# A change to a kernel

A Trainium2 kernel in Tile for eight cores. Each change is traced through the code before it is run; then its result is given, and at the end why.

## The inputs

From the reference program:

~~~python
D_MODEL = 1024
BATCH = 1
SEQ = 256
DEPTH = 2
N_MIXERS = 3
BLOCK = 128
RMS_EPS = 1e-6
SWA_HEADS = 16
SWA_KV_HEADS = 2
SWA_HEAD_DIM = 64
SWA_WINDOW = 128
REL_BUCKETS = 32
REL_MAX_DIST = 128
SB_HEADS = 16
SB_HEAD_DIM = 64
MLA_HEADS = 16
MLA_NOPE_DIM = 64
MLA_ROPE_DIM = 32
MLA_V_DIM = 64
MLA_Q_RANK = 384
MLA_KV_RANK = 256
ROPE_THETA = 10000.0
FFN_DIM = 2816
N_EXPERTS = 8
TOP_K = 2
EXPERT_DIM = 3584
kernel_name = 'hybrid_swa_stickbreak_mla_moe_trunk'
_drawn_inputs = setup_float32
def setup_float32(seed: int = 0) -> dict:
    key = jax.random.key(0)
    ks = jax.random.split(key, 24)
    f32 = jnp.float32
    nA, nB, nC = _n_layers_of(0), _n_layers_of(1), _n_layers_of(2)
    n_dense, n_moe = len(range(0, DEPTH, 2)), len(range(1, DEPTH, 2))
    def w(k, shape, fan_in):
        return jax.random.normal(k, shape, f32) * (fan_in ** -0.5)
    def gain(k, shape):
        return 1.0 + 0.02 * jax.random.normal(k, shape, f32)
    qkv_a = (SWA_HEADS + 2 * SWA_KV_HEADS) * SWA_HEAD_DIM
    mla_down = MLA_Q_RANK + MLA_KV_RANK + MLA_ROPE_DIM
    return {
        'x': jax.random.normal(ks[0], (BATCH, SEQ, D_MODEL), f32),
        'rel_bias': 0.5 * jax.random.normal(ks[1], (REL_BUCKETS, SWA_HEADS), f32),
        'attn_norm': gain(ks[2], (DEPTH, D_MODEL)),
        'ffn_norm': gain(ks[3], (DEPTH, D_MODEL)),
        'final_norm': gain(ks[4], (D_MODEL,)),
        'swa_w_qkv': w(ks[5], (nA, D_MODEL, qkv_a), D_MODEL),
        'swa_b_qkv': 0.02 * jax.random.normal(ks[6], (nA, qkv_a), f32),
        'swa_sinks': 0.5 * jax.random.normal(ks[7], (nA, SWA_HEADS), f32),
        'swa_w_o': w(ks[8], (nA, SWA_HEADS * SWA_HEAD_DIM, D_MODEL), SWA_HEADS * SWA_HEAD_DIM),
        'sb_w_qkv': w(ks[9], (nB, D_MODEL, 3 * SB_HEADS * SB_HEAD_DIM), D_MODEL),
        'sb_w_o': w(ks[10], (nB, SB_HEADS * SB_HEAD_DIM, D_MODEL), SB_HEADS * SB_HEAD_DIM),
        'mla_w_down': w(ks[11], (nC, D_MODEL, mla_down), D_MODEL),
        'mla_q_norm': gain(ks[12], (nC, MLA_Q_RANK)),
        'mla_w_uq': w(ks[13], (nC, MLA_Q_RANK, MLA_HEADS * (MLA_NOPE_DIM + MLA_ROPE_DIM)), MLA_Q_RANK),
        'mla_kv_norm': gain(ks[14], (nC, MLA_KV_RANK)),
        'mla_w_ukv': w(ks[15], (nC, MLA_KV_RANK, MLA_HEADS * (MLA_NOPE_DIM + MLA_V_DIM)), MLA_KV_RANK),
        'mla_w_o': w(ks[16], (nC, MLA_HEADS * MLA_V_DIM, D_MODEL), MLA_HEADS * MLA_V_DIM),
        'ffn_w_gate': w(ks[17], (n_dense, D_MODEL, FFN_DIM), D_MODEL),
        'ffn_w_up': w(ks[18], (n_dense, D_MODEL, FFN_DIM), D_MODEL),
        'ffn_w_down': w(ks[19], (n_dense, FFN_DIM, D_MODEL), FFN_DIM),
        'moe_router': w(ks[20], (n_moe, D_MODEL, N_EXPERTS), D_MODEL),
        'moe_w_gate': w(ks[21], (n_moe, N_EXPERTS, D_MODEL, EXPERT_DIM), D_MODEL),
        'moe_w_up': w(ks[22], (n_moe, N_EXPERTS, D_MODEL, EXPERT_DIM), D_MODEL),
        'moe_w_down': w(ks[23], (n_moe, N_EXPERTS, EXPERT_DIM, D_MODEL), EXPERT_DIM),
    }
def setup_float32(seed=0):
    import zlib
    import numpy as np
    out = dict(_drawn_inputs(seed))
    spreads = {}
    factors = {'final_norm': 2.872, 'swa_sinks': 5.349}
    for name, (base, spread) in spreads.items():
        noise = np.random.default_rng([zlib.crc32(name.encode()), seed]).standard_normal(out[name].shape)
        drawn = base * np.exp(spread * noise) if base else spread * noise
        out[name] = __import__('jax').numpy.asarray(drawn.astype(out[name].dtype))
    for name, factor in factors.items():
        out[name] = (out[name] * factor).astype(out[name].dtype)
    return out
def setup_inputs():
    return {k: jnp.asarray(v).astype(jnp.bfloat16) for k, v in setup_float32(0).items()}
~~~

## The kernel

This version passes the check below. Parts that the changes do not touch are left out, as marked.

~~~python
import math
from contextlib import ExitStack
import ml_dtypes
import numpy as np
import concourse.bass as bass
from concourse import mybir
from concourse.dve_ops import TENSOR_MUL_SAT
A = ("core_a", "core_b", "hbm")
BF = mybir.dt.bfloat16
F32 = mybir.dt.float32
F16 = mybir.dt.float16
F32R = mybir.dt.float32r
I32 = mybir.dt.int32
ALU = mybir.AluOpType
ACTF = mybir.ActivationFunctionType
AX = mybir.AxisListType
NEG = -1.0e30
EPS = 1e-6
NW = 15
BIG = 3.38e38
LNEXP = "natural_log_exp_and_others"
NAG = 6
def input_shard_spec():
    return {
        "rel_bias": (None, A),
        "ffn_norm": (None, A),
# ... lines 27 to 31 left out
        "ffn_w_down": (None, A, None),
        "moe_router": (None, A, None),
        "moe_w_gate": (None, A, None, None),
        "moe_w_up": (None, A, None, None),
        "moe_w_down": (None, A, None, None),
    }
def _bucket(d):
    if d < 16:
        return d
    v = np.float32(np.log(np.float32(d) / np.float32(16)) / np.float32(math.log(8.0)) * np.float32(16))
    return min(16 + int(v), 31)
def _tables():
    bf = ml_dtypes.bfloat16
    r = np.arange(128)
    ident = np.eye(128)
    rev = np.eye(128)[::-1]
    gt = np.where(r[None, :] > r[:, None], 0.0, NEG)
    c1 = np.concatenate([rev, gt], axis=1).astype(bf)
    same = (r[:, None] // 64 == r[None, :] // 64) & (r[:, None] % 16 == r[None, :] % 16)
    pick = np.zeros((128, 2, 64))
    for half in range(2):
        pick[r, half, (r // 32) * 16 + r % 16] = (r // 16) % 2 == half
    fold = np.zeros((128, 16))
    fold[r, r % 16] = 1.0
    c2 = np.concatenate([same / 1024.0, pick.reshape(128, 128), fold], axis=1).astype(bf)
    e = np.zeros((32, 256))
    for j in range(256):
        e[_bucket((127 - j) % 128), j] = 1.0
    oh = np.eye(8)
    return ident.astype(bf), c1, c2, e.astype(bf), oh.astype(bf)
def kernel(tc, ins, outs):
    nc = tc.nc
    out = outs[0]
    groups = [list(range(8))]
    id_np, c1_np, c2_np, e_np, oh_np = _tables()
    id_d = nc.inline_tensor(id_np, name="id_tab")
    c1_d = nc.inline_tensor(c1_np, name="c1_tab")
    c2_d = nc.inline_tensor(c2_np, name="c2_tab")
    e_d = nc.inline_tensor(e_np, name="e_tab")
    oh_d = nc.inline_tensor(oh_np, name="oh_tab")
    pid = nc.sync.partition_id()
    pidg = nc.gpsimd.partition_id()
    pidt = nc.tensor.partition_id()
    with ExitStack() as stack:
        sb = stack.enter_context(tc.sbuf_pool(name="sb", bufs=1))
        psp = stack.enter_context(tc.psum_pool(name="ps", bufs=5))
        wpool = stack.enter_context(tc.sbuf_pool(name="wpool", bufs=NW))
        def T(shape, dt, name, **k):
            return sb.tile(shape, dt, name=name, **k)
        F = T
        def W():
            return wpool.tile([128, 4096], BF, name="wch", tag="wch")
        def after(inst, trig):
            tc.add_manual_dep(inst.ins, trig.ins.name,
                              mybir.DependencyInfo(mybir.DependencyClass.Sync, mybir.DependencyReason.DATA))
        def AG(name, dt=BF):
            return sb.tile([128, 8, 256], dt, name=name, tag="ag", bufs=NAG)
        def view(ch, off, a, b):
            return ch[:, off:off + a * b].rearrange("p (a b) -> p a b", a=a)
        def PS(shape=(128, 512), dt=F32, name="bank"):
            return psp.tile(list(shape), dt, name=name, tag="bank")
        def PS2():
            return psp.tile([128, 2, 512], F32, name="two", tag="two", bufs=1)
        def order(later, earlier):
            tc.add_manual_dep(later.ins, earlier.ins.name,
                              mybir.DependencyInfo(mybir.DependencyClass.NoSync, mybir.DependencyReason.DATA))
        pe_last = [None]
        def MM(*a, **k):
            pe_last[0] = nc.tensor.matmul(*a, **k)
            return pe_last[0]
        def TR(*a, **k):
            pe_last[0] = nc.tensor.transpose(*a, **k)
            return pe_last[0]
        def warm(count):
            behind = pe_last[0]
            bank = psp.tile([128, 512], F32, name="idle", tag="idle", bufs=1)
            for _ in range(count):
                m = nc.tensor.matmul(bank[:].rearrange("p (a j) -> p a j", a=4), lhsT=ones[:],
                                     rhs=ones[:].unsqueeze(1).to_broadcast([128, 4, 128]), start=True, stop=True)
                if behind is not None:
                    order(m, behind)
                behind = m
            pe_last[0] = behind
        def load_lnexp(behind):
            t = nc.scalar.preload_act_table_set(LNEXP)
            order(t, behind)
            return t
        stack.enter_context(tc.manual_schedule(
            engines={mybir.EngineType.PE, mybir.EngineType.Activation, mybir.EngineType.DVE, mybir.EngineType.SP}))
        x = ins["x"][0]
        ones = T([128, 128], BF, "ones")
# ... lines 123 to 135 left out
        for n in range(2):
            nc.sync.dma_start(out=xt[n][:], in_=x[n * 128:(n + 1) * 128, :])
        nc.scalar.preload_act_table_set(LNEXP)
        c1 = T([128, 256], BF, "c1")
        nc.sync.dma_start(out=c1[:], in_=c1_d[:, :])
        rev, gt = c1[:, 0:128], c1[:, 128:256]
        wqkv = ins["swa_w_qkv"][0].rearrange("(k p) f -> p k f", p=128)
        ch0, ch1, ch2, ch3, ch4 = W(), W(), W(), W(), W()
        wq = view(ch0, 0, 8, 128)
        wkv = ch0[:, 1024:2048].rearrange("p (k j d) -> p k j d", k=8, j=2)
        kvh = pid // 4
        wo = view(ch1, 0, 8, 128)
        nc.sync.dma_start(out=wo, in_=ins["swa_w_o"][0].rearrange("(p k) f -> p k f", k=8))
        nc.sync.dma_start(out=wq, in_=wqkv[:, :, bass.ds(pid * 128, 128)])
        for j in range(2):
            nc.sync.dma_start(out=wkv[:, :, j, :], in_=wqkv[:, :, bass.ds(kvh * 64 + 1024 + j * 128, 64)])
        stg0 = F([8, 128], BF, "stg0")
        stga = F([2, 128], BF, "stga")
        stg = F([3, 128], BF, "stg")
        bvt = F([128, 64], BF, "bvt")
        sinkb = F([128, 2], BF, "sinkb")
        b = ins["swa_b_qkv"][0]
        kvg = pidg // 4
        nc.gpsimd.dma_start(out=stg0[:], in_=ins["attn_norm"][0].rearrange("(k p) -> k p", p=128))
        def row(t, i, ap, lo=0, hi=128):
            nc.gpsimd.dma_start(out=t[i:i + 1, lo:hi], in_=ap.rearrange("(o p) -> o p", o=1))
        row(stga, 0, b[bass.ds(pidg * 128, 128)])
        row(stga, 1, b[bass.ds(kvg * 64 + 1024, 64)], 0, 64)
        row(stga, 1, b[bass.ds(kvg * 64 + 1024, 64)], 64, 128)
        nc.gpsimd.dma_start(out=sinkb[:], in_=ins["swa_sinks"][0].partition_broadcast(128))
        nc.gpsimd.dma_start(out=bvt[:], in_=b[bass.ds(kvg * 64 + 1152, 64)].partition_broadcast(128))
        row(stg, 0, ins["ffn_norm"][0])
        row(stg, 1, ins["attn_norm"][1, bass.ds(pidg * 128, 128)])
        row(stg, 2, ins["ffn_norm"][1])
        wg, wu = view(ch2, 0, 8, 352), view(ch3, 0, 8, 352)
        wd = view(ch4, 0, 3, 1024)
        c2 = T([128, 272], BF, "c2")
        up_t = T([128, 128], BF, "up")
        le_t = T([128, 128], BF, "le")
        lneg_t = T([128, 128], BF, "lneg")
        iota_t = T([128, 256], BF, "iota")
        fold = T([128, 240], BF, "fold")
        pick = T([128, 2, 192], BF, "pick")
        gf1b = T([128, 128], BF, "gf1b")
        upper, le, lneg, iota1 = up_t[:], le_t[:], lneg_t[:], iota_t[:]
        wsb = ch1[:, 1024:4096].rearrange("p (t r d) -> p t r d", t=3, r=8)
        wo2 = view(ch2, 2816, 8, 128)
        wdr = ins["ffn_w_down"][0]
        wsbr = ins["sb_w_qkv"][0].rearrange("(k p) f -> p k f", p=128)
        def front_loads_a():
            nc.sync.dma_start(out=wg, in_=ins["ffn_w_gate"][0].rearrange("(k p) f -> p k f", p=128))
            nc.sync.dma_start(out=wu, in_=ins["ffn_w_up"][0].rearrange("(k p) f -> p k f", p=128))
        def load_wsb(j, half, gate=None):
            ks = slice(half * 4, half * 4 + 4)
            d = nc.sync.dma_start(out=wsb[:, j, ks], in_=wsbr[:, ks, bass.ds(pid * 128 + j * 1024, 128)])
            if gate is not None:
                after(d, gate)
        def front_loads_b():
            nc.sync.dma_start(out=wd[:, 0:2, :], in_=wdr[0:256].rearrange("(t p) d -> p t d", p=128))
            nc.sync.dma_start(out=wd[0:96, 2, :], in_=wdr[256:352])
            nc.sync.dma_start(out=wo2, in_=ins["sb_w_o"][0].rearrange("(p k) f -> p k f", k=8))
            for i in range(3):
                load_wsb(i // 2, i % 2)
        def load_c2(gate):
            d = nc.sync.dma_start(out=c2[:], in_=c2_d[:, :])
            after(d, gate)
        negones = F([128, 128], BF, "negones")
# ... lines 203 to 206 left out
        nc.vector.tensor_copy(ident16[:], ident)
        warm(8)
        pg = PS()
        MM(pg[0:2, 0:256], lhsT=relb[:], rhs=et[:], start=True, stop=True)
        gs = F([2, 256], BF, "gs")
        nc.vector.tensor_copy(gs[:], pg[0:2, 0:256])
        hk = F([128, 2, 128], BF, "hk")
        for h in range(2):
            src = gs[h:h + 1, 0:128]
            nc.sync.dma_start(out=hk[:, h, :], in_=bass.AP(src.tensor, src.offset, [list(src.ap[0]), [1, 128], [1, 128]]))
        front_loads_a()
        front_loads_b()
        routb = T([128, 8], BF, "routb")
        ohp = T([128, 8], BF, "ohp")
        gfin = T([128, 256], BF, "gfin")
        fn = ins["final_norm"][:]
        def late_loads():
            nc.gpsimd.dma_start(out=routb[:], in_=ins["moe_router"][0])
            nc.gpsimd.dma_start(out=ohp[:], in_=oh_d[bass.ds(pidg, 1), :].squeeze(0).partition_broadcast(128))
            for n in range(2):
                nc.gpsimd.dma_start(out=gfin[n * 64:(n + 1) * 64], in_=bass.AP(fn.tensor, fn.offset, [[256, 4], [0, 16], [1, 256]]))
        ones8 = onesf[0:8, :]
        v0 = F([128, 2, 384], F16, "v0")
        v1 = F([128, 2, 384], F16, "v1")
        nc.gpsimd.memset(v0[:], 0.0)
        nc.gpsimd.memset(v1[:], 0.0)
        nc.gpsimd.memset(fold[:], 0.0)
        nc.gpsimd.memset(pick[:], 0.0)
        late_loads()
        mgr = ins["moe_w_gate"][0, 0].rearrange("(k p) f -> p k f", p=128)
        mur = ins["moe_w_up"][0, 0].rearrange("(k p) f -> p k f", p=128)
        mdr = ins["moe_w_down"][0, 0].rearrange("(t p) d -> p t d", p=128)
        mchunks, mch, nquart = [], [], [0]
        def prefetch(count, gate=None):
            end = min(nquart[0] + count, 88)
            while nquart[0] < end:
                i, q = divmod(nquart[0], 4)
                if q == 0:
                    mch.append(W())
                    mchunks.append(view(mch[i], 0, 8, 512) if i < 14 else view(mch[i], 0, 14, 256))
                n = 2 if q % 2 == 0 and end - nquart[0] >= 2 else 1
                nquart[0] += n
                if i < 14:
                    ks = slice(q * 2, (q + n) * 2)
                    dst = mchunks[i][:, ks, :]
                    src = (mgr, mur)[i % 2][:, ks, (i // 2) * 512:(i // 2 + 1) * 512]
                else:
                    j = i - 14
                    f0, f1 = q * 7 // 2, (q + n) * 7 // 2
                    dst = mchunks[i][:, f0:f1, :]
                    t0 = (j % 2) * 14
                    src = mdr[:, t0 + f0:t0 + f1, (j // 2) * 256:(j // 2 + 1) * 256]
                d = nc.sync.dma_start(out=dst, in_=src)
                if gate is not None:
                    after(d, gate)
# ... lines 262 to 272 left out
        nc.scalar.activation(out=rt0[:], in_=rt0[:], func=ACTF.Exp, scale=-0.5)
        hT = AG("hT")
        dg = F([128, 2, 128], F32, "dg")
        rb0 = F([128, 256], F32, "rb0")
        pts = []
        for half in range(2):
            pt = PS((128, 1024), BF)
            for kk in range(4):
                k = half * 4 + kk
                for n in range(2):
                    TR(pt[:, kk * 256 + n * 128: kk * 256 + n * 128 + 128], xt[n][:, k * 128:(k + 1) * 128], ident)
            pts.append(pt)
        pvt2 = PS((128, 1024), BF)
        TR(pvt2[:, 0:2], stga[:], ident[0:2, 0:2])
        for half in range(2):
            pt = pts[half]
            for kk in range(4):
                k = half * 4 + kk
                if kk < 3:
                    nc.vector.tensor_scalar(out=hT[:, k, :], in0=pt[:, kk * 256:(kk + 1) * 256], scalar1=g0[:, k:k + 1],
                                            scalar2=None, op0=ALU.mult)
                else:
                    nc.scalar.activation(out=hT[:, k, :], in_=pt[:, kk * 256:(kk + 1) * 256], func=ACTF.Copy,
                                         scale=g0[:, k:k + 1])
            if half == 0:
                for n in range(2):
                    nc.vector.tensor_scalar(out=dg[:, n, :], in0=identf[:], scalar1=rt0[:, n:n + 1], scalar2=None, op0=ALU.mult)
# ... lines 300 to 303 left out
        irb0 = F([128, 256], F32, "irb0")
        e0row = F([1, 256], F32, "e0row")
        def proj_T(w_of_k, src_of_k, n=256):
            p = PS()
            for k in range(8):
                MM(p[:, 0:n], lhsT=w_of_k(k), rhs=src_of_k(k), start=(k == 0), stop=(k == 7))
            return p
# ... lines 311 to 334 left out
        for h in range(2):
            S = pS[h]
# ... lines 337 to 341 left out
        for h in range(2):
            S = pS[h]
# ... lines 344 to 380 left out
        po = PS()
# ... lines 382 to 396 left out
        for h in range(2):
            MM(po[:, 0:256], lhsT=v0[:, 0, h * 128:(h + 1) * 128], rhs=pT[:, h, 0:256], start=(h == 0), stop=False)
            MM(po[:, 128:256], lhsT=v0[:, 1, h * 128:(h + 1) * 128], rhs=pT[:, h, 256:384], start=False, stop=(h == 1))
        o0 = F([128, 256], F16, "o0")
        o0i = nc.vector.tensor_copy(o0[:], po[:, 0:256])
        last = [None]
        def allgather(dst, src, cc, sem, pattern="R p f -> S p R f", **k):
            inc = cc.remote_dma_broadcast_einops(dst, src, remote_sem=sem, repeat=pattern, **k)
            last[0] = cc.last_trigger
            cc.wait_inc(sem, inc, acquire=[dst])
        o0a = AG("o0a", F16)
        with tc.collective(replica_groups=groups, shared_outs=[o0a[:]], sems=1) as cc:
            allgather(o0a[:], o0[:], cc, cc.sems[0], "R (a j) f -> S (R a) j f", sizes={"j": 8})
        load_c2(o0i)
        load_wsb(1, 1, o0i)
        load_wsb(2, 0, o0i)
        warm(6)
        nc.vector.tensor_scalar(out=lneg, in0=upper, scalar1=-1.0, scalar2=None, op0=ALU.add)
        pio = PS()
# ... lines 416 to 427 left out
        nc.vector.tensor_scalar(out=e0row[:], in0=r0sq[:], scalar1=128.0 * EPS, scalar2=None, op0=ALU.mult)
        nc.vector.reciprocal(irb0[:], rb0[:])
        routg = F([128, 8], F32, "routg")
        nc.vector.tensor_scalar(out=routg[:], in0=routb[:], scalar1=gf1, scalar2=None, op0=ALU.mult)
        def norm_exchange(tag, xg, xf, ahead, first):
            sqb = F([128, 256], BF, f"sqb{tag}", tag="sqb")
            nc.scalar.activation(out=sqb[:], in_=xf, func=ACTF.Square)
            p = PS()
            MM(p[0:1, 0:256], lhsT=ones[:, 0:1], rhs=sqb[:], start=True, stop=True)
            row = F([1, 256], F32, f"row{tag}")
            if first:
                rowi = nc.vector.scalar_tensor_tensor(out=row[:], in0=p[0:1, 0:256], scalar=128.0 * EPS, in1=r0sq[:],
                                                      op0=ALU.add, op1=ALU.mult)
            else:
                rowi = nc.vector.tensor_tensor(out=row[:], in0=p[0:1, 0:256], in1=e0row[:], op=ALU.add)
            xa = AG(f"xa{tag}", F16)
            ra = F([8, 256], F32, f"ra{tag}")
            with tc.collective(replica_groups=groups, shared_outs=[xa[:], ra[:]], sems=2) as cc:
                allgather(xa[:], xg[:], cc, cc.sems[0])
                allgather(ra[:], row[:], cc, cc.sems[1], "R p f -> S (R p) f")
            prefetch(4, rowi)
            prefetch(ahead, last[0])
            warm(6)
            pr = PS()
            MM(pr[:, 0:256], lhsT=ones8.bitcast(F32R), rhs=ra[:].bitcast(F32R), start=True, stop=True)
            rb = F([128, 256], F32, f"rb{tag}")
            nc.scalar.activation(out=rb[:], in_=pr[:, 0:256], func=ACTF.Ln, scale=1.0 / 1024)
            nc.scalar.activation(out=rb[:], in_=rb[:], func=ACTF.Exp, scale=-0.5)
            return xa, rb
        px = PS()
        for n in range(2):
            MM(px[:, n * 128:(n + 1) * 128], lhsT=xt[n][:, bass.ds(pidt * 128, 128)], rhs=ident, start=(n == 0), stop=False)
        for k in range(8):
            m = MM(px[:, 0:256], lhsT=wo[:, k, :], rhs=o0a[:, k, :], start=False, stop=(k == 7))
            if k == 0:
                load_wsb(2, 1, m)
                prefetch(3, m)
        x1 = F([128, 256], F32, "x1")
        xg1 = F([128, 256], F16, "xg1")
        nc.vector.scalar_tensor_tensor(out=xg1[:], in0=px[:, 0:256], scalar=gf0, in1=rb0[:], op0=ALU.mult, op1=ALU.mult)
        x1a, rb1 = norm_exchange("1", xg1, px[:, 0:256], 8, True)
        nc.vector.tensor_tensor(out=x1[:], in0=px[:, 0:256], in1=rb0[:], op=ALU.mult)
        dgf = T([128, 128], BF, "dgf")
        nc.vector.tensor_scalar(out=dgf[:], in0=ident, scalar1=gf1, scalar2=None, op0=ALU.mult)
        nc.vector.tensor_copy(fold[:, 112:128], c2[:, 256:272])
        nc.vector.tensor_copy(pick[:, :, 64:128], c2[:, 128:256].rearrange("p (h m) -> p h m", h=2))
        rr1 = F([128, 256], F32, "rr1")
        nc.vector.tensor_tensor(out=rr1[:], in0=rb1[:], in1=rb0[:], op=ALU.mult)
        acts = []
        pgf = PS()
        MM(pgf[:, 0:128], lhsT=ones[:], rhs=dgf[:], start=True, stop=True)
        nc.scalar.copy(gf1b[:], pgf[:, 0:128])
        for ft in range(3):
            fs = 128 if ft < 2 else 96
            pgu = PS()
            for j, w in ((0, wg), (1, wu)):
                for k in range(8):
                    MM(pgu[0:fs, j * 256:(j + 1) * 256], lhsT=w[:, k, ft * 128:ft * 128 + fs], rhs=x1a[:, k, :],
                                     start=(k == 0), stop=(k == 7))
            tg = F([128, 256], F32, "tg", bufs=2)
            nc.vector.tensor_tensor(out=tg[0:fs, :], in0=pgu[0:fs, 0:256], in1=rb1[0:fs, :], op=ALU.mult)
            silu_i = nc.scalar.activation(out=tg[0:fs, :], in_=tg[0:fs, :], func=ACTF.Silu)
            ug = F([128, 256], F32, "ug", tag=f"t_fa{ft % 2 + 1}")
# ... lines 491 to 494 left out
            if ft == 1:
                prefetch(5, silu_i)
        load_lnexp(silu_i)
        yp = AG("yp", F16)
        for d in range(8):
            if d % 2 == 0 or d > 5:
                pd = PS()
            pdd = pd[:, 0:256] if d > 5 else pd[:, d % 2 * 256:(d % 2 + 1) * 256]
            for ft in range(3):
                fs = 128 if ft < 2 else 96
                MM(pdd, lhsT=wd[0:fs, ft, d * 128:(d + 1) * 128], rhs=acts[ft][0:fs, :], start=(ft == 0), stop=(ft == 2))
            if d > 5:
                ypi = (nc.scalar.copy if d == 6 else nc.vector.tensor_copy)(yp[:, d, :], pdd)
            elif d % 2:
                (nc.vector.tensor_copy if d == 3 else nc.scalar.copy)(yp[:, d - 1:d + 1, :].rearrange("p a b -> p (a b)"), pd[:])
        ypa = AG("ypa", F16)
        with tc.collective(replica_groups=groups, shared_outs=[ypa[:]], sems=1) as cc:
            inc = cc.remote_dma_broadcast_einops(ypa[:], yp[:], remote_sem=cc.sems[0], rearrange="R p S e -> S p R e")
            cc.wait_inc(cc.sems[0], inc, acquire=[ypa[:]])
        prefetch(2, ypi)
        warm(6)
        px = PS()
        MM(px[:, 0:256], lhsT=identf[:], rhs=x1[:], start=True, stop=False)
        for r in range(8):
            m = MM(px[:, 0:256], lhsT=ident, rhs=ypa[:, r, :], start=False, stop=(r == 7))
            if r == 0:
                prefetch(1, m)
        xg2 = F([128, 256], F16, "xg2")
        nc.vector.tensor_scalar(out=xg2[:], in0=px[:, 0:256], scalar1=ga1, scalar2=None, op0=ALU.mult)
        x2a, rb2 = norm_exchange("2", xg2, px[:, 0:256], 7, False)
        x2 = F([128, 256], F32, "x2")
        nc.vector.tensor_tensor(out=x2[:], in0=px[:, 0:256], in1=irb0[:], op=ALU.mult)
        pZ2 = PS2()
        pZ = [pZ2[:, h, :] for h in range(2)]
        def masks(Z):
            MM(Z[:, 0:384].rearrange("p (a j) -> p a j", a=3)[:, 0:3:2, :], lhsT=ident,
               rhs=gt.unsqueeze(1).to_broadcast([128, 2, 128]), start=True, stop=False)
        for h in range(2):
            masks(pZ[h])
        pq = proj_T(lambda k: wsb[:, 0, k, :], lambda k: x2a[:, k, :])
        pk = proj_T(lambda k: wsb[:, 1, k, :], lambda k: x2a[:, k, :])
        q1 = F([128, 256], F16, "q1", tag="t_qa")
        k1 = F([128, 256], F16, "k1", tag="t_ka")
        nc.vector.scalar_tensor_tensor(out=q1[:], in0=pq[:, 0:256], scalar=0.125, in1=rb2[:], op0=ALU.mult, op1=ALU.mult)
        nc.vector.tensor_tensor(out=k1[:], in0=pk[:, 0:256], in1=rb2[:], op=ALU.mult)
        rt2 = F([128, 2], F32, "rt2")
        dsc = F([128, 128], F32, "dsc")
        pv = PS()
        for n in range(2):
            for k in range(8):
# ... lines 545 to 550 left out
        for last_z, banks in ((True, pZ), (False, pR)):
            for h in range(2):
                Z = banks[h]
                hs = slice(h * 64, (h + 1) * 64)
                if not last_z:
                    masks(Z)
                MM(Z[:, 0:128], lhsT=k1[hs, 0:128], rhs=q1[hs, 0:128], start=False, stop=False)
                MM(Z[:, 128:256], lhsT=k1[hs, 0:128], rhs=q1[hs, 128:256], start=False, stop=False)
                MM(Z[:, 256:384], lhsT=k1[hs, 128:256], rhs=q1[hs, 128:256], start=False, stop=last_z)
        warm(4)
        for h in range(2):
            min_i = nc.vector.tensor_scalar(out=az[:, h, :], in0=pZ[h][:, 0:384], scalar1=40.0, scalar2=None, op0=ALU.min)
        prefetch(3, min_i)
        for h in range(2):
            nc.scalar.activation(out=az[:, h, :], in_=az[:, h, :], func=ACTF.Exp)
# ... lines 566 to 571 left out
            nc.vector.tensor_scalar(out=v1v[:, n, :, 0:64], in0=pv[:, n * 128:(n + 1) * 128].rearrange("p (h d) -> p h d", h=2),
                                    scalar1=rt2[:, n:n + 1], scalar2=None, op0=ALU.mult)
        for h in range(2):
            sp_i = nc.vector.tensor_tensor(out=sp[:, h, :], in0=pZ[h][:, 0:384], in1=az[:, h, :], op=ALU.max)
        for h in range(2):
            Z = pR[h]
            MM(Z[:, 0:256], lhsT=lneg, rhs=sp[:, h, 0:256], start=False, stop=False)
            MM(Z[:, 256:384], lhsT=lneg, rhs=sp[:, h, 256:384], start=False, stop=False)
            MM(Z[:, 128:256], lhsT=negones[:], rhs=sp[:, h, 256:384], start=False, stop=True)
            warm(2)
            nc.scalar.activation(out=at[:, h, :], in_=Z[:, 0:384], func=ACTF.Exp)
        po = PS()
        for h in range(2):
            MM(po[:, 0:256], lhsT=v1[:, 0, h * 128:(h + 1) * 128], rhs=at[:, h, 0:256], start=(h == 0),
                             stop=False)
            MM(po[:, 128:256], lhsT=v1[:, 1, h * 128:(h + 1) * 128], rhs=at[:, h, 256:384], start=False,
                             stop=(h == 1))
        o1 = F([128, 256], F16, "o1")
        o1i = nc.vector.tensor_copy(o1[:], po[:, 0:256])
        o1a = AG("o1a", F16)
        with tc.collective(replica_groups=groups, shared_outs=[o1a[:]], sems=1) as cc:
            allgather(o1a[:], o1[:], cc, cc.sems[0], "R (a j) f -> S (R a) j f", sizes={"j": 8})
        prefetch(3, o1i)
        warm(6)
        p3 = PS()
        for n in range(2):
            MM(p3[:, n * 128:(n + 1) * 128], lhsT=x2[:, n * 128:(n + 1) * 128], rhs=identf[:], start=(n == 0), stop=False)
        p3t = proj_T(lambda k: wo2[:, k, :], lambda k: o1a[:, k, :])
        prefetch(3, pe_last[0])
        x3t = F([128, 256], F32, "x3t", tag="t_fa1")
        nc.vector.tensor_tensor(out=x3t[:], in0=p3t[:, 0:256], in1=x2[:], op=ALU.add)
        sq3 = F([128, 256], F32, "sq3", tag="t_fa2")
        nc.scalar.activation(out=sq3[:], in_=x3t[:], func=ACTF.Square)
        for n in range(2):
            ns = slice(n * 128, (n + 1) * 128)
            for k in range(8):
                MM(p3[:, ns], lhsT=o1a[:, k, ns], rhs=wo2[:, k, :], start=False, stop=(n == 1 and k == 7))
        plg = PS()
        for n in range(2):
            ns = slice(n * 128, (n + 1) * 128)
            MM(plg[:, n * 9:n * 9 + 8], lhsT=x3t[:, ns], rhs=routg[:], start=True, stop=True)
# ... lines 613 to 620 left out
        nc.vector.tensor_tensor(out=x3[:, :, 1, :], in0=p3v, in1=x3[:, :, 0, :], op=ALU.subtract)
        h3a = AG("h3a")
        lga = T([128, 8, 18], F32, "lga")
        x3a = T([128, 4, 128], BF, "x3a")
        with tc.collective(replica_groups=groups, shared_outs=[h3a[:], lga[:], x3a[:]], sems=3) as cc:
            allgather(lga[:], lgs[:], cc, cc.sems[1])
            allgather(h3a[:], xg3[:].rearrange("p n c -> p (n c)"), cc, cc.sems[0])
            inc = cc.remote_dma_broadcast_einops(x3a[:], x3[:].rearrange("p n h c -> p (n h) c"), remote_sem=cc.sems[2],
                                                 rearrange="R (S t) g c -> S (R t) g c")
            cc.wait_inc(cc.sems[2], inc, acquire=[x3a[:]])
        prefetch(88, x3i)
        warm(6)
        lg = T([128, 2, 9], F32, "lg")
        nc.vector.tensor_reduce(out=lg[:].rearrange("p n e -> p (n e)"), in_=lga[:].rearrange("p r c -> p c r"), axis=AX.X,
# ... lines 635 to 658 left out
        MM(ppos[:, 1:2], lhsT=ones[:], rhs=selb[:, 0:1], start=False, stop=True)
        warm(4)
        cnt = T([1, 1], I32, "cnt")
        nc.vector.tensor_scalar(out=cnt[:], in0=ppos[0:1, 2:3], scalar1=1.0, scalar2=None, op0=ALU.max)
        posm = T([128, 2], F32, "posm")
        nc.vector.scalar_tensor_tensor(out=posm[:], in0=ppos[:, 0:2], scalar=1.0, in1=selb[:], op0=ALU.add, op1=ALU.mult)
        P = T([128, 2, 256], BF, "P")
# ... lines 666 to 668 left out
        shape = {}
        for eng in (nc.tensor, nc.scalar, nc.vector):
            reg = eng.shape_register(0)
            shape[id(eng)] = (reg, eng.move_shape([reg], [[(1, eng.value_load(cnt[0:1, 0:1], min_val=1, max_val=256))]]))
        def dyn(eng, ap):
            return ap.shape_from_register(shape[id(eng)][0])
        def shaped(eng, inst):
            tc.add_manual_dep(inst.ins, shape[id(eng)][1].ins.name,
                              mybir.DependencyInfo(mybir.DependencyClass.NoSync, mybir.DependencyReason.DATA))
            return inst
        def mm(out_, lhsT, rhs, start, stop):
            shaped(nc.tensor, MM(dyn(nc.tensor, out_), lhsT=lhsT, rhs=dyn(nc.tensor, rhs), start=start, stop=stop))
        def dcopy(eng, out_, in_):
            if eng is nc.scalar:
                shaped(eng, eng.activation(out=dyn(eng, out_), in_=dyn(eng, in_), func=ACTF.Copy))
            else:
                shaped(eng, eng.tensor_copy(out=dyn(eng, out_), in_=dyn(eng, in_)))
        PT = T([128, 2, 256], BF, "PT")
        rs = AG("rs")
        pm = PS2()
        grp = T([128, 128], F32, "grp")
        nc.vector.tensor_copy(grp[:], c2[:, 0:128])
        def transpose_onehot():
            ptp = PS((128, 1024), BF)
            for s in range(2):
                for n in range(2):
                    TR(ptp[:, s * 256 + n * 128:s * 256 + (n + 1) * 128], P1[:, n, s * 128:(s + 1) * 128], ident)
            nc.vector.tensor_copy(PT[:].rearrange("p s t -> p (s t)"), ptp[:, 0:512])
        def residual(n):
            for half in range(2):
                for j in range(2):
                    MM(pm[:, 0, half * 128:(half + 1) * 128], lhsT=pick[:, half, 64 - 64 * n:192 - 64 * n],
                       rhs=x3a[:, n * 2 + j, :], start=(n == 0 and half == 0 and j == 0), stop=False)
        xe = AG("xe")
        for r in range(8):
            pxe = PS()
            for n in range(2):
                mm(pxe[:, 0:256], h3a[:, r, n * 128:(n + 1) * 128], P[:, n, :], n == 0, n == 1)
            dcopy(nc.scalar if r in (3, 5, 7) else nc.vector, xe[:, r, :], pxe[:, 0:256])
        sgt = T([128, 2, 256], F32, "sgt", tag="t_xt0")
        sgs = [sgt[:, i, :] for i in range(2)]
        ytt = T([128, 2, 2, 256], BF, "ytt", tag="t_xt1")
        nc.gpsimd.memset(ytt[:], 0.0)
        yTs = [ytt[:, i] for i in range(2)]
        aes = [AG(f"ae{i}") for i in range(4)]
        P1 = T([128, 2, 256], BF, "P1")
        wgt = T([128, 2], F32, "wgt")
        def combine_weights():
            for n in range(2):
                nc.vector.tensor_scalar(out=P1[:, n, :], in0=iota1, scalar1=posm[:, n:n + 1], scalar2=None, op0=ALU.is_equal)
            nc.vector.tensor_scalar(out=wgt[:], in0=dl[:, :, 1], scalar1=1.0, scalar2=None, op0=ALU.add)
            nc.vector.reciprocal(wgt[:], wgt[:])
            nc.vector.tensor_tensor(out=wgt[:], in0=wgt[:], in1=dl[:, :, 0], op=ALU.mult)
            nc.vector.tensor_tensor(out=wgt[:], in0=wgt[:], in1=selb[:], op=ALU.mult)
# ... lines 723 to 735 left out
        load_lnexp(silu_i)
        with tc.collective(replica_groups=groups, shared_outs=[rs[:]], sems=4) as cc:
            def down(dp):
                pys = [PS(), PS()]
                for q in range(4):
                    for j in range(2):
                        for f in range(q * 7, q * 7 + 7):
                            mm(pys[j][:, 0:256], mchunks[14 + dp * 2 + f // 14][:, f % 14, j * 128:(j + 1) * 128],
                               aes[f // 8][:, f % 8, :], f == 0, f == 27)
                    if dp == 0 and q == 0:
                        transpose_onehot()
                    if dp > 0 and q == 0:
                        ys = token_rows(dp - 1)
                    if dp > 0 and q == 1:
                        combine(dp - 1, ys)
                    if dp == 3 and q < 2:
                        residual(q)
                    if dp > 1 and q < 3:
                        warm(1)
                for j in range(2):
                    dcopy((nc.vector, nc.scalar)[j], yTs[dp % 2][:, j, :], pys[j][:, 0:256])
            def token_rows(dp):
                yT = yTs[dp % 2]
                ys = []
                for s in range(2):
                    pt = PS((128, 1024), BF)
                    for j in range(2):
                        TR(pt[:, j * 128:(j + 1) * 128], yT[:, j, s * 128:(s + 1) * 128], ident)
                    y = sb.tile([128, 256], BF, name=f"y{s}", bufs=2)
                    if s == 0:
                        nc.vector.tensor_copy(y[:], pt[:, 0:256])
                    else:
                        nc.scalar.copy(y[:], pt[:, 0:256])
                    ys.append(y)
                return ys
            def combine(dp, ys):
                od = sb.tile([128, 2, 256], BF, name="od", bufs=2)
                for n in range(2):
                    pc = PS()
                    for s in range(2):
                        MM(pc[:, 0:256], lhsT=PT[:, s, n * 128:(n + 1) * 128], rhs=ys[s][:], start=(s == 0), stop=(s == 1))
                    if n == 0:
                        nc.vector.tensor_scalar(out=od[:, n, :], in0=pc[:, 0:256], scalar1=wgt[:, n:n + 1], scalar2=None,
                                                op0=ALU.mult)
                    else:
                        nc.scalar.activation(out=od[:, n, :], in_=pc[:, 0:256], func=ACTF.Copy, scale=wgt[:, n:n + 1])
                piece = rs[:, dp * 2:dp * 2 + 2, :]
                inc = cc.remote_dma_broadcast_einops(piece, od[:], remote_sem=cc.sems[dp],
                                                     rearrange="R (S t) n e -> S (R t) n e")
                cc.wait_inc(cc.sems[dp], inc, acquire=[piece])
            for dp in range(4):
                down(dp)
            combine(3, token_rows(3))
            for dp in range(4):
                if dp == 3:
                    warm(2)
                for n in range(2):
                    j = n * 4 + dp
                    MM(pm[:, 0, 0:256], lhsT=fold[:, 112 - 16 * j:240 - 16 * j], rhs=rs[:, dp * 2 + n, :],
                       start=False, stop=(dp == 3 and n == 1))
        z = pm[:, 0, 0:256]
        ssz = T([128, 1], F32, "ssz")
        nc.scalar.activation(out=sq[:, 0:256], in_=z, func=ACTF.Square, accum_out=ssz[:])
        zg = T([128, 256], F32, "zg", tag="t_fa1")
        nc.vector.tensor_tensor(out=zg[:], in0=z, in1=gfin[:], op=ALU.mult)
        pz = PS()
        MM(pz[:, 0:1], lhsT=grp[:], rhs=ssz[:], start=True, stop=True)
        rz = T([128, 1], F32, "rz")
        nc.scalar.activation(out=rz[:], in_=pz[:, 0:1], func=ACTF.Ln, bias=epst[:])
        nc.scalar.activation(out=rz[:], in_=rz[:], func=ACTF.Exp, scale=-0.5)
        fo = T([128, 256], BF, "fo")
        nc.vector.tensor_scalar(out=fo[:], in0=zg[:], scalar1=rz[:], scalar2=None, op0=ALU.mult)
        fa = AG("fa")[:].rearrange("p a b -> p (a b)").rearrange("p (n d) -> p n d", n=2)
        with tc.collective(replica_groups=groups, shared_outs=[fa], sems=2) as cc:
            for n in range(2):
                allgather(fa[:, n, :], fo[n * 64:(n + 1) * 64, :], cc, cc.sems[n], "R (i t) e -> S (R t) (i e)", sizes={"i": 4})
        for n in range(2):
            (nc.sync, nc.scalar)[n].dma_start(out=out[0, n * 128:(n + 1) * 128, :], in_=fa[:, n, :])
~~~

## The check

Each version is built for the chip and then run in the instruction-level simulator with its race detector on. The run must end, and the outputs must be finite and agree with the reference within bounds. A version can fail by a data race, a semaphore race, a deadlock, NaN or inf, wrong values, a read of memory that it has not written, or a refusal by the build. The simulator fills memory that was never written with NaN and refuses most reads of bytes that still belong to an earlier tile. Tile gives a tile its slot at its first write; tiles of one tag take their slots in the order in which the code first writes them, while other ready work may be reordered; a deadlock over slots is found when the kernel is built. The race detector takes semaphore waits and drains, with what follows from them, as order. Queue order serves between TensorE's matmuls and transposes, except in the row-tile case below; on another engine it does not order a compute instruction's write after an earlier compute instruction's read, whatever the distance. It also counts as data races, when nothing orders them, two engines on one PSUM bank and 32-partition quadrant, reads included; two matmuls from different row tiles of one tiling mode into one bank and quadrant; and two Pool instructions in which different Q7 cores both read or both write the same 16 partitions, the cores being counted from each operand's start partition. A wait on an engine's compute instruction covers its earlier compute instructions. Most reads of SBUF or PSUM bytes last written under another tensor's name are refused, padding included.

## Change 1, to the kernel above

~~~diff
--- before.py
+++ after.py
@@ -4,6 +4,7 @@
 import numpy as np
 import concourse.bass as bass
 from concourse import mybir
+from concourse.libnrt import get_dma_mask_from_physical, logical_to_physical_core_id
 from concourse.dve_ops import TENSOR_MUL_SAT
 A = ("core_a", "core_b", "hbm")
 BF = mybir.dt.bfloat16
@@ -47,12 +48,12 @@
     rev = np.eye(128)[::-1]
     gt = np.where(r[None, :] > r[:, None], 0.0, NEG)
     c1 = np.concatenate([rev, gt], axis=1).astype(bf)
-    same = (r[:, None] // 64 == r[None, :] // 64) & (r[:, None] % 16 == r[None, :] % 16)
+    same = r[:, None] // 4 == r[None, :] // 4
     pick = np.zeros((128, 2, 64))
     for half in range(2):
-        pick[r, half, (r // 32) * 16 + r % 16] = (r // 16) % 2 == half
-    fold = np.zeros((128, 16))
-    fold[r, r % 16] = 1.0
+        pick[r, half, r % 16 * 4 + r // 32] = (r // 16) % 2 == half
+    fold = np.zeros((128, 64))
+    fold[r, r % 16 * 4] = 1.0
     c2 = np.concatenate([same / 1024.0, pick.reshape(128, 128), fold], axis=1).astype(bf)
     e = np.zeros((32, 256))
     for j in range(256):
@@ -169,12 +170,12 @@
         row(stg, 2, ins["ffn_norm"][1])
         wg, wu = view(ch2, 0, 8, 352), view(ch3, 0, 8, 352)
         wd = view(ch4, 0, 3, 1024)
-        c2 = T([128, 272], BF, "c2")
+        c2 = T([128, 320], BF, "c2")
         up_t = T([128, 128], BF, "up")
         le_t = T([128, 128], BF, "le")
         lneg_t = T([128, 128], BF, "lneg")
         iota_t = T([128, 256], BF, "iota")
-        fold = T([128, 240], BF, "fold")
+        fold = T([128, 256], BF, "fold")
         pick = T([128, 2, 192], BF, "pick")
         gf1b = T([128, 128], BF, "gf1b")
         upper, le, lneg, iota1 = up_t[:], le_t[:], lneg_t[:], iota_t[:]
@@ -223,8 +224,7 @@
         def late_loads():
             nc.gpsimd.dma_start(out=routb[:], in_=ins["moe_router"][0])
             nc.gpsimd.dma_start(out=ohp[:], in_=oh_d[bass.ds(pidg, 1), :].squeeze(0).partition_broadcast(128))
-            for n in range(2):
-                nc.gpsimd.dma_start(out=gfin[n * 64:(n + 1) * 64], in_=bass.AP(fn.tensor, fn.offset, [[256, 4], [0, 16], [1, 256]]))
+            nc.gpsimd.dma_start(out=gfin[:], in_=bass.AP(fn.tensor, fn.offset, [[0, 32], [256, 4], [1, 256]]))
         ones8 = onesf[0:8, :]
         v0 = F([128, 2, 384], F16, "v0")
         v1 = F([128, 2, 384], F16, "v1")
@@ -469,7 +469,7 @@
         nc.vector.tensor_tensor(out=x1[:], in0=px[:, 0:256], in1=rb0[:], op=ALU.mult)
         dgf = T([128, 128], BF, "dgf")
         nc.vector.tensor_scalar(out=dgf[:], in0=ident, scalar1=gf1, scalar2=None, op0=ALU.mult)
-        nc.vector.tensor_copy(fold[:, 112:128], c2[:, 256:272])
+        nc.vector.tensor_copy(fold[:, 128:192], c2[:, 256:320])
         nc.vector.tensor_copy(pick[:, :, 64:128], c2[:, 128:256].rearrange("p (h m) -> p h m", h=2))
         rr1 = F([128, 256], F32, "rr1")
         nc.vector.tensor_tensor(out=rr1[:], in0=rb1[:], in1=rb0[:], op=ALU.mult)
@@ -523,7 +523,10 @@
         nc.vector.tensor_scalar(out=xg2[:], in0=px[:, 0:256], scalar1=ga1, scalar2=None, op0=ALU.mult)
         x2a, rb2 = norm_exchange("2", xg2, px[:, 0:256], 7, False)
         x2 = F([128, 256], F32, "x2")
-        nc.vector.tensor_tensor(out=x2[:], in0=px[:, 0:256], in1=irb0[:], op=ALU.mult)
+        def dealt(ap):
+            return ap.rearrange("p (n s t) -> p s n t", n=2, s=8)
+        nc.vector.tensor_tensor(out=dealt(x2[:]), in0=px[:, 0:256].rearrange("p (s n t) -> p s n t", s=8, n=2),
+                                in1=irb0[:].rearrange("p (s n t) -> p s n t", s=8, n=2), op=ALU.mult)
         pZ2 = PS2()
         pZ = [pZ2[:, h, :] for h in range(2)]
         def masks(Z):
@@ -587,11 +590,11 @@
             MM(po[:, 128:256], lhsT=v1[:, 1, h * 128:(h + 1) * 128], rhs=at[:, h, 256:384], start=False,
                              stop=(h == 1))
         o1 = F([128, 256], F16, "o1")
-        o1i = nc.vector.tensor_copy(o1[:], po[:, 0:256])
+        o1i = nc.vector.tensor_copy(dealt(o1[:]), po[:, 0:256].rearrange("p (s n t) -> p s n t", s=8, n=2))
         o1a = AG("o1a", F16)
         with tc.collective(replica_groups=groups, shared_outs=[o1a[:]], sems=1) as cc:
             allgather(o1a[:], o1[:], cc, cc.sems[0], "R (a j) f -> S (R a) j f", sizes={"j": 8})
-        prefetch(3, o1i)
+        prefetch(4, o1i)
         warm(6)
         p3 = PS()
         for n in range(2):
@@ -790,8 +793,8 @@
                 if dp == 3:
                     warm(2)
                 for n in range(2):
-                    j = n * 4 + dp
-                    MM(pm[:, 0, 0:256], lhsT=fold[:, 112 - 16 * j:240 - 16 * j], rhs=rs[:, dp * 2 + n, :],
+                    j = n * 64 + dp
+                    MM(pm[:, 0, 0:256], lhsT=fold[:, 128 - j:256 - j], rhs=rs[:, dp * 2 + n, :],
                        start=False, stop=(dp == 3 and n == 1))
         z = pm[:, 0, 0:256]
         ssz = T([128, 1], F32, "ssz")
@@ -805,9 +808,17 @@
         nc.scalar.activation(out=rz[:], in_=rz[:], func=ACTF.Exp, scale=-0.5)
         fo = T([128, 256], BF, "fo")
         nc.vector.tensor_scalar(out=fo[:], in0=zg[:], scalar1=rz[:], scalar2=None, op0=ALU.mult)
-        fa = AG("fa")[:].rearrange("p a b -> p (a b)").rearrange("p (n d) -> p n d", n=2)
-        with tc.collective(replica_groups=groups, shared_outs=[fa], sems=2) as cc:
-            for n in range(2):
-                allgather(fa[:, n, :], fo[n * 64:(n + 1) * 64, :], cc, cc.sems[n], "R (i t) e -> S (R t) (i e)", sizes={"i": 4})
-        for n in range(2):
-            (nc.sync, nc.scalar)[n].dma_start(out=out[0, n * 128:(n + 1) * 128, :], in_=fa[:, n, :])
+        fa = AG("fa")
+        with tc.collective(replica_groups=groups, shared_outs=[fa[:]], sems=1) as cc:
+            for arm in tc.SwitchCoreId([mybir.EngineType.Pool], n=128):
+                rank = arm.logical % 8
+                first = arm.logical - rank
+                phys = [logical_to_physical_core_id(first + r) for r in range(8)]
+                masks = [get_dma_mask_from_physical(p, phys[0]) for p in phys]
+                cc.remote_dma(fa[:, rank, :], fo[:], remote_sem=cc.sems[0], pid=phys[0] % 8, routing_id=arm.pa.rid,
+                              dma_engine_mask=masks[rank])
+                if rank == 0:
+                    cc.wait_inc(cc.sems[0], sum(m.bit_count() for m in masks), acquire=[fa[:]])
+        dst = out[0].rearrange("(r u) (i e) -> (u i) r e", r=8, e=256)
+        for n in range(2):
+            (nc.sync, nc.scalar)[n].dma_start(out=dst[n * 64:(n + 1) * 64], in_=fa[n * 64:(n + 1) * 64])
~~~

### Trace

1. Hunks in order.
 - An import adds two core-id helpers.
 - `_tables` changes `same`, `pick` and `fold`. `c2` becomes 128+128+64 = 320 columns.
 - The tile `c2` grows to 320 columns and `fold` to 256.
 - `gfin` loads in one DMA.
 - The fold copy moves to `fold[:, 128:192]`.
 - `x2` and `o1` are written through `dealt`.
 - `prefetch(3, o1i)` becomes `prefetch(4, o1i)`, which touches the `wch` slots.
 - The final fold matmul uses `j = n * 64 + dp`.
 - The closing gather of `fa` becomes `remote_dma` in `SwitchCoreId` arms with one semaphore. Both output DMAs read `fa` through a new view of `out`.

2. Is the token order consistent? The source `"p (s n t) -> p s n t"` puts token 32s+16n+t at [s, n, t]. `dealt` stores it at column n·128+16s+t. Token 0 goes to 0, token 16 (s=0, n=1) to 128, token 255 (s=7, n=1, t=15) to 255. `x2` and `o1` use the same map. The attention of layer 1 reads `x2a`, which comes from `xg2`, still in the original order. `p3`, `p3t` and `x3t` combine only dealt `x2` with dealt `o1a`. The order matches.

3. Are the dealt operands legal? Each has partitions plus three free dims, and the Trainium skill names three 3-D patterns for tensor_tensor. `px` is the only PSUM input of the `x2` instruction; `irb0` is SBUF. Every column of both outputs is written, so no padding remains.

4. Does `residual` land correctly? `x3a` on core S has partition 16R+t. For n=0 the slice is `pick[:, half, 64:192]`, for n=1 it is 0:128. The nonzero output row is 64n+4t+R//2, in half R%2. With R=7, t=15, n=1 the row is 64+60+3 = 127. So row 4u+i holds feature quarter i of token 32S+u, with u=16n+t.

5. Does the fold agree? `fold` has ones at column 128+4t. The slice starts at 128−j, so the output row is 4t+64n+dp. First trip, j=0: columns 128:256, rows 0 to 60. Middle trip, dp=2, n=0: columns 126:254, rows 2 to 62. Last trip, j=67: columns 61:189, rows 67 to 127. All stay inside 256 columns. `memset(fold[:], 0.0)` fills the rest, and the copy replaces all 64 middle columns. `rs[:, dp*2+n]` is quarter dp of block n, so it meets the residual.

6. Norm and gain: a token occupies four adjacent rows, which `r // 4` groups; 1/1024 is exact in bf16. The `gfin` source `[[0,32],[256,4],[1,256]]` has 32,768 elements and gives row 4u+i the gain at 256i. A repeated source is allowed by the Trainium skill's DMA page. These agree.

7. Can the extra quarter deadlock the weight slots? The count before `o1i` is 3, 15, 20, 22, 23, 34, 37. The call now ends at 41 instead of 40. From 37 the pieces are chunk 9 q=1, then q=2 and 3 together, then chunk 10 q=0 alone. Ten chunks plus `ch0` to `ch4` fill 15 slots, so chunk 10 needs an old one. `ch1` is first written before `ch0`. `ch0` ends with layer 0's projections. `ch1` holds `wo` and `wsb`, and the last `wsb` use feeds q1, k1 and pv, all ahead of `o1i`. The next call makes 44, then the rest follow. No circular wait appears.

8. Space: `c2` grows by 96 bytes per partition and `fold` by 32. This growth is small.

9. Who writes `fa`? The removed code called `allgather` for each n, a broadcast to every core followed by `cc.wait_inc(sem, inc, acquire=[dst])` on every core. The new line is `cc.remote_dma(fa[:, rank, :], fo[:], ..., pid=phys[0] % 8, ...)`. Rank 0 sends slice 0 to core phys[0], rank 3 sends slice 3 there, rank 7 sends slice 7 there. Core 0 of the group receives all eight slices. No line sends to ranks 1 to 7.

10. Core 0's wait: `sum(m.bit_count() for m in masks)` covers eight senders, each with its own `masks[rank]`. It stands under `if rank == 0`. The output DMAs follow the Pool arm that acquires `fa`. For core 0 the writes are complete and ordered, provided each masked engine adds one; the helper's value cannot be formed from the code. The view `"(r u) (i e) -> (u i) r e"` merges u (step 1024) with i (4 steps of 256), so row 4u+i, slice r is token 32r+u. Core 0's output agrees.

11. What do ranks 1 to 7 read? Is there a branch around the final loop? `(nc.sync, nc.scalar)[n].dma_start(out=dst[...], in_=fa[...])` stands outside the arms, so every core runs both DMAs. On rank 1 nothing has written `fa`, locally or remotely, and no wait delivers data. `fa` is the fifteenth tile of tag `ag`, whose six slots were all used, by `hT`, `o0a`, later `rs`, `xe` and the `ae` tiles. Those bytes were last written under one of those names. Does `shared_outs=[fa[:]]` write them? It names the destination; it moves no data.

12. Could those reads be harmless? Even if only core 0's result were compared, the check refuses most reads of bytes last written under another tensor's name. On seven cores the read covers all 128 partitions and 4,096 bytes each. It depends on no schedule. Should the refusal not apply there, those cores would return stale values.

13. Left-out lines include part of `input_shard_spec` and the middle of the attention and MoE; none can add a remote write after the new gather.

14. Weighing: layout, gain, fold and prefetch close. The one fault is the closing gather, which fills `fa` on one core while all eight read it. The stale read comes before any comparison of values, so the forecast is a refused read of another tile's bytes. The remaining doubt is whether the run holds cores 1 to 7 to that rule.

Verdict before the run: it reads memory that it has not written, or goes out of bounds (chance of passing: 39 in 100).

### Result

The version read memory that it had not written, or went out of bounds.

~~~text
concourse.bass_interp.WorkerFailure: Worker process crashed during simulation: 2 (exit code 1), 3 (exit code 1), 4 (exit code 1), 5 (exit code 1), 8 (exit code 1)
Worker 2 raised RuntimeError: Attempt to read data for sbuf tensor fa_1900 (id: 176) accessed memory that's potentially conflicting with
- xa1_431 (line 89, id: 77)
- xe_945 (line 89, id: 151)
~~~

## Trying a fix

Step 11 found it: worker 2 of the five crashed workers refuses `fa_1900` (id 176) over bytes of `xa1_431` (id 77) and `xe_945` (id 151). Every core reads `fa`, so every core needs all eight slices; `allgather` delivers them and keeps the new layout and single semaphore.

~~~diff
--- before.py
+++ after.py
@@ -811,13 +811,5 @@
         fa = AG("fa")
         with tc.collective(replica_groups=groups, shared_outs=[fa[:]], sems=1) as cc:
-            for arm in tc.SwitchCoreId([mybir.EngineType.Pool], n=128):
-                rank = arm.logical % 8
-                first = arm.logical - rank
-                phys = [logical_to_physical_core_id(first + r) for r in range(8)]
-                masks = [get_dma_mask_from_physical(p, phys[0]) for p in phys]
-                cc.remote_dma(fa[:, rank, :], fo[:], remote_sem=cc.sems[0], pid=phys[0] % 8, routing_id=arm.pa.rid,
-                              dma_engine_mask=masks[rank])
-                if rank == 0:
-                    cc.wait_inc(cc.sems[0], sum(m.bit_count() for m in masks), acquire=[fa[:]])
+            allgather(fa[:], fo[:], cc, cc.sems[0])
         dst = out[0].rearrange("(r u) (i e) -> (u i) r e", r=8, e=256)
         for n in range(2):
~~~

The broadcast puts rank R's `fo` into `fa[:, R, :]` on all cores, and `acquire` makes both output DMAs wait. Its shapes and pattern match the `h3a` gather, and no tile is added. The dealt order, `pick`, `fold` and `gfin` agree by recount. The remaining risk is a value or ordering fault that the refused read hid, in left-out lines or in the merged output view; it looks small. Chance of passing: 91 in 100.

The patched version was refused by the build.

~~~text
[INTERNAL_ERROR] [NCC_INLA001] Unhandled exception with message: === BIR verification failed ===
Reason: Instruction output is consumed by FP32r matmult I-458 but is not rounded to FP32r
Instruction: I-433
Opcode: RemoteDMABroadcastHostgenTriggerAnt
Instruction Source: (RemoteDMABroadcastHostgenTriggerAnt: I-433)Source Kernel "test_kernel:timed_kernel"File "kernel.py",line 445
~~~

### A second try, on top of the first

The first fault no longer shows, but the run stopped in the build, so whether its patch suffices is not yet tested. The build refuses I-433, a `RemoteDMABroadcastHostgenTriggerAnt` from line 445. Counted from the hunk at 469, that is the `with tc.collective` of `norm_exchange`, which gathers `xa` and `ra`. The matmul I-458 is then likely `MM(pr[:, 0:256], ...)`, which reads `ra[:].bitcast(F32R)`. The remote copy carries the fp32 bits of `row`, and `bitcast` rounds nothing. These lines also stand in the passing kernel, so which line of the change exposed them cannot be formed from the print. A repair can supply rounded operands or read fp32 as fp32. The second needs no tile and covers both calls of `norm_exchange`.

~~~diff
--- before.py
+++ after.py
@@ -450,5 +450,5 @@
             warm(6)
             pr = PS()
-            MM(pr[:, 0:256], lhsT=ones8.bitcast(F32R), rhs=ra[:].bitcast(F32R), start=True, stop=True)
+            MM(pr[:, 0:256], lhsT=ones8, rhs=ra[:], start=True, stop=True)
             rb = F([128, 256], F32, f"rb{tag}")
             nc.scalar.activation(out=rb[:], in_=pr[:, 0:256], func=ACTF.Ln, scale=1.0 / 1024)
~~~

Without the bitcasts no printed matmul reads FP32r. `ones8` and `ra` are both F32, as in the `identf` with `x2` matmul, and the shapes, bank and row tile stay as they were, so the sums should hold. The doubts are an FP32r use in a left-out line, the unexplained passing of the same lines before, and a fault of the closing gather that the build refusal still hides. Chance of passing: 77 in 100.

The patched version passed the check.

The run confirms that the patched version builds, ends and gives the right values; it was not run on a chip. Both patches cure: `allgather` fills `fa` on each core, at the price of the sends to one core, and the plain fp32 operands remove the refused FP32r read, giving up that format. The first hunk alone was refused by the build and so was never simulated; the second was not tried alone. Why the kernel before the change built with the same bitcasts stays open. The import of the two core-id helpers is now unused.

## Why change 1 failed

The rule that decides the first fault stands in the check: most reads of bytes last written under another tensor's name are refused. Before the change, an `allgather` for each n filled `fa` on every core, and its `wait_inc` held the output DMAs. In the changed version the join pads the other arms' counts up to rank 0's total, so on ranks 1 to 7 that wait is met without data.

The build's rule, as applied to the first patch, decides the second fault: a remote copy's output that an FP32r matmul reads must be rounded to FP32r. A remote copy does not round, and a `bitcast` only renames the type. The check builds a version before it simulates it, and the version of change 1 reached the simulator with the same bitcasts; by that order its build was not refused. What in the first patch brought the refusal up is not shown, nor whether a chip would give wrong sums with the bitcasts.

By the code a chip is harmed too by the first fault: seven cores would store stale bytes in `out`. Whether a caller uses those copies is not shown, and no chip run was made.

The trace in hindsight. The forecast was right for the first fault. Steps 9 and 11 decided it, and what they find about who writes and who reads `fa` holds. Step 11's list of earlier tiles contains `xe` but omits `xa1`, which the message also names. Five workers crashed and at most one of them can be rank 0, so the result settles step 12's doubt: the rule is applied on cores other than rank 0.

The patched version keeps `prefetch(4, o1i)` and the new row layout. Its pass bears out step 7's finding of no circular wait and the agreement found in steps 2 to 6. Step 7's count itself, which crosses left-out lines, is not shown by a run, and the mask sum of step 10 left with the arms, so it stays unsettled. Step 14 speaks of one fault; no step foresaw the FP32r refusal, which appeared in the build after the first patch.

To carry over. When an all-to-all gather is replaced by sends to one core, check that each later read of the destination is confined to that core too, or that the other cores get the data another way, since a `wait_inc` in its arm delivers no data to the others.
